# A change to a kernel

A Trainium2 kernel in raw Bass. Each change is traced through the code before it is run; then its result is given, and at the end why.

## The inputs

From the reference program:

~~~python
D_MODEL = 1024
BATCH = 1
SEQ = 256
DEPTH = 1
D_MIX = D_MODEL
D_CONV = D_MIX // 2
CONV_GROUPS = 8
D_GLA = D_MIX - D_CONV
GLA_HEADS = 4
HEAD_V = D_GLA // GLA_HEADS
HEAD_K = HEAD_V // 2
D_GLA_K = GLA_HEADS * HEAD_K
GATE_RANK = 16
GATE_NORMALIZER = 16.0
CHUNK = 64
D_FF = 2816
CONV_WIDTH = 3
EPS = 1e-6
SPLIT_SIZES = (D_CONV, D_CONV, D_CONV,
               D_GLA_K, D_GLA_K, D_GLA, D_GLA,
               GATE_RANK, GATE_RANK)
D_IN = sum(SPLIT_SIZES)
QBLK = 128
P_DIM = 256
MLA_HEADS = 8
Q_LORA = 256
KV_LORA = 128
NOPE_D = 64
ROPE_D = 32
V_D = 64
ROPE_THETA = 10000.0
ML_HEADS = 4
ML_HD = 128
ML_W = ML_HEADS * ML_HD
CONV_K = 4
MIX_W = MLA_HEADS * V_D + ML_W
IN_W = Q_LORA + KV_LORA + ROPE_D + ML_W + ML_W + ML_HEADS + ML_HEADS
N_GROUPS = 4
EXPERTS_PER_GROUP = 8
N_EXPERTS = N_GROUPS * EXPERTS_PER_GROUP
TOP_K = 2
D_EXPERT = 256
MOE_BLK = 128
_drawn_inputs = setup_inputs
def setup_inputs(seed=0):
    out = dict(first_inputs(seed))
    for name, value in second_inputs(seed + 1).items():
        if name != "x":
            out[name + "_2"] = value
    return out
def setup_inputs(seed=0):
    import zlib
    import numpy as np
    out = dict(_drawn_inputs(seed))
    spreads = {}
    factors = {'gate_bias_fwd': 2.871,
     'gate_bias_bwd': 2.804,
     'q_norm_g_2': 8.0,
     'kv_norm_g_2': 7.984,
     'conv_b_2': 3.882,
     'b_igate_2': 64.0,
     'mh_norm_g_2': 13.791,
     'ml_skip_2': 24.863,
     'b_router_group_2': 64.0,
     'b_router_expert_2': 42.057,
     'norm_ple_g_2': 64.0,
     'norm_ffn_g_2': 6.189}
    for name, (base, spread) in spreads.items():
        noise = np.random.default_rng([zlib.crc32(name.encode()), seed]).standard_normal(out[name].shape)
        drawn = base * np.exp(spread * noise) if base else spread * noise
        out[name] = jnp.asarray(drawn.astype(out[name].dtype))
    for name, factor in factors.items():
        out[name] = (out[name] * factor).astype(out[name].dtype)
    return out
~~~

## The kernel

This version passes the check below. Parts that the changes do not touch are left out, as marked.

~~~python
from contextlib import ExitStack
import numpy as np
import concourse.bass as bass
from concourse import mybir
F32 = mybir.dt.float32
F32R = mybir.dt.float32r
BF16 = mybir.dt.bfloat16
I32 = mybir.dt.int32
ALU = mybir.AluOpType
ACT = mybir.ActivationFunctionType
AX = mybir.AxisListType.X
P = 128
SEQ = 256
TB = SEQ // P
D = 1024
KD = D // P
# ... lines 17 to 26 left out
A_HEADS = 8
NOPE, ROPE, VD = 64, 32, 64
QL, KVL = 256, 128
HQ = NOPE + ROPE
A_SCALE = 1.0 / float(np.sqrt(NOPE + ROPE))
THETA = 10000.0
M_HEADS = 4
C2_KR, C2_XM, C2_Z, C2_I = QL + KVL, QL + KVL + ROPE, QL + KVL + ROPE + 512, QL + KVL + ROPE + 1024
N_EXP, N_GRP, EPG, F_EXP = 32, 4, 8, 256
COLS = 4
CAP = P // COLS
# ... lines 38 to 42 left out
UNIT = 4096
SLOTS = 6
# ... lines 45 to 50 left out
def build(nc, a, out):
    with ExitStack() as ctx:
        sems = {}
        STEPS = {
# ... lines 55 to 75 stand in the diff
        shared = {}
        for group, steps in STEPS.items():
# ... lines 78 to 81 left out
        def at(name, n):
            return n + shared[name][1] if name in shared else n
        def sig(name):
            name = shared[name][0] if name in shared else name
            if name not in sems:
                sems[name] = ctx.enter_context(nc.semaphore(name))
            return sems[name]
        def sb(name, shape, dt=F32):
            return ctx.enter_context(nc.sbuf_tensor(name, shape, dt))
        ps = ctx.enter_context(nc.psum_tensor("ps", [P, 8, 512], F32))
        x_tok = sb("x_tok", [P, TB, D])
        hh_at = -(-nc.sbuf_base // 32) * 32
        hh = sb("hh", [P, 2 * TB * D])
        hn = hh[:, 0:TB * D].rearrange("p (b d) -> p b d", b=TB)
        hT = hh[:, TB * D:2 * TB * D].rearrange("p (k t) -> p k t", k=KD)
        W_at = -(-nc.sbuf_base // 32) * 32
        W = sb("W", [P, SLOTS * UNIT])
# ... lines 99 to 101 left out
        ident = sb("ident", [P, P])
        ones = sb("ones", [P, P])
# ... lines 104 to 124 left out
        off = [0]
        def take(n):
            o = off[0]
            off[0] += n
            assert off[0] <= NAR, off
            return arena[:, o:o + n]
        def v3(t, a_):
            return t.rearrange("p (a b) -> p a b", a=a_)
        def v4(t, a_, b_):
            return t.rearrange("p (a b c) -> p a b c", a=a_, b=b_)
# ... lines 135 to 168 left out
        off[0] = 0
        iot = take(SEQ)
# ... lines 171 to 181 stand in the diff
        sel4 = v3(take(512), 4)
# ... lines 183 to 189 stand in the diff
        FRONT = NAR - 4 * UNIT
        assert off[0] <= FRONT
        off[0] = FRONT
# ... lines 193 to 196 left out
        KEEP = off[0]
        assert (arena_at // 4 + KEEP) % 8 == 0
        w_up_hl = [v4(t, 4, KD) for t in split_pair("w_up", arena_at, KEEP, 4096)]
        uact_hl = [v4(t, 2, 2) for t in split_pair("uact", arena_at, KEEP + 8192, 1024)]
        hT_hl = [v3(t, KD) for t in split_pair("hT", W_at, 0, 2048)]
# ... lines 202 to 212 stand in the diff
        assert off[0] <= KEEP + UNIT
        off[0] = KEEP + UNIT
        cT = v3(take(768), 3)
# ... lines 216 to 218 left out
        assert off[0] <= KEEP + 2 * UNIT
        off[0] = KEEP + 2 * UNIT
# ... lines 221 to 223 left out
        hmt = v3(take(1024), 2)
        assert off[0] <= NAR
        off[0] = FRONT
        qTa = v3(take(2048), A_HEADS)
        v2 = v3(take(1024), 2)
        gat = v3(take(6 * 128 + 256), 4)
        assert off[0] <= KEEP
        sP = [v3(hn[:, 0, 512 * q:512 * q + 512], 2) for q in range(2)]
# ... lines 232 to 235 left out
        amx = [small[:, 8 + 2 * q:10 + 2 * q] for q in range(2)]
        asum = [small[:, 12 + 2 * q:14 + 2 * q] for q in range(2)]
# ... lines 238 to 245 stand in the diff
        rint = take(16).bitcast(I32)
        TEMP = off[0]
# ... lines 248 to 291 left out
        w_down = a["w_down"][0].rearrange("(k p) n -> p k n", p=P)
# ... lines 293 to 297 left out
        dense_low = [rounded(f"dense_low{s}", W_at, s * UNIT, UNIT) for s in RAW]
        dense_high = [rounded(f"dense_high{s}", W_at, s * UNIT, UNIT) for s in HIGH]
# ... lines 300 to 309 stand in the diff
        wpg = [ring(NCHUNK + 1 + h).rearrange("p (k n) -> p k n", k=KD) for h in range(2)]
        def panel(n):
            s = RAW[n % 4] * UNIT
            return W[:, s:s + UNIT].rearrange("p (k n) -> p k n", k=KD)
# ... lines 314 to 317 left out
        U = [W[:, s * UNIT:(s + 1) * UNIT].rearrange("p (k g n) -> p k g n", k=KD, g=2) for s in (2, 3)]
        DN = [W[:, 4 * UNIT + s * 2048:4 * UNIT + (s + 1) * 2048].rearrange("p (i n) -> p i n", i=2) for s in (0, 1)]
        KV_AT = (((5, 0), (1, 0), (5, 256)), ((0, 0), (6, 0), (0, 256)))
# ... lines 321 to 324 left out
        def _(sp):
# ... lines 326 to 341 left out
            def load_down(i, s):
                sp.dma_start(DN[s], w_down[:, bass.ds(i * 2, 2), :]).then_inc(sig(f"down_landed{s}"), 16)
# ... lines 344 to 350 left out
            def reload(i, q):
                sp.wait_ge(sig("up_low"), i * 8 + 4 * q + 4)
# ... lines 353 to 368 stand in the diff
                reload(i, 0)
                reload(i, 1)
            reload(NPAIR // 2 - 1, 0)
# ... lines 372 to 378 stand in the diff
            sp.dma_start(wm[:, 2], a["w_mv_2"][0].rearrange("h d e -> d h e")).then_inc(sig("wm_landed"), 16)
            sp.dma_start(PAN[4], w_o[:, :, 0:512]).then_inc(sig("wo0_landed"), 16)
# ... lines 381 to 416 left out
        def _(pool):
# ... lines 418 to 435 left out
                               base=CH - 1, pattern=[[0, 2], [0, CH]], channel_multiplier=-1).then_inc(sig("mask_cut"), 1)
            pool.affine_select(out=mask2[:, :, CH:P], in_=mask2[:, :, CH:P], compare_op=ALU.is_ge, fill=0.0,
# ... lines 438 to 450 stand in the diff
                      allow_small_or_imprecise_dtypes=True).then_inc(sig("cleared2"), 1)
            pool.wait_ge(sig("cleared2"), n + 1)
            pool.affine_select(out=sel4[0:4], in_=sel4[0:4], compare_op=ALU.not_equal, fill=-1.0, base=0,
                               pattern=[[-1, 4], [0, P]], channel_multiplier=1).then_inc(sig("const2"), 1)
            pool.wait_ge(sig("const2"), 1)
            pool.affine_select(out=cmask[:, 0:P], in_=cmask[:, 0:P], compare_op=ALU.is_ge, fill=NEG, base=0,
                               pattern=[[1, P]], channel_multiplier=-1).then_inc(sig("const2"), 1)
            pool.wait_ge(sig("const2"), 2)
            pool.affine_select(out=ustrict, in_=ustrict, compare_op=ALU.is_gt, fill=0.0, base=0,
                               pattern=[[1, P]], channel_multiplier=-1).then_inc(sig("const2"), 1)
# ... lines 461 to 484 stand in the diff
            def link(ins, count=[0]):
                count[0] += 1
                ins.then_inc(sig("act_chain"), 1)
                act.wait_ge(sig("act_chain"), count[0])
            act.dma_start(prow[0:NROW, :], a["rows"]).then_inc(sig("rows_landed"), 16)
            act.dma_start(frow3, a["conv_ffn"][0].rearrange("t (r c) -> r t c", c=P)).then_inc(sig("frow_landed"), 16)
            def norm(r, halves=range(TB)):
                for b in halves:
# ... lines 493 to 500 left out
                    act.activation(stat[:, 4 * r + 2 + b:4 * r + 3 + b], stat[:, 4 * r + b:4 * r + b + 1], ACT.Sqrt,
                                   bias=epsc[:]).then_inc(sig("std_ready"), 1)
            def post_norm(r):
                for b in range(TB):
# ... lines 505 to 508 left out
                    act.activation(stat[:, c + 2:c + 3], stat[:, c:c + 1], ACT.Sqrt,
                                   bias=epsc[:]).then_inc(sig("ystd_ready"), 1)
# ... lines 511 to 591 left out
            def conv_mlp(p, q, h, more=True):
# ... lines 593 to 598 left out
                for g, c in ((0, cgt[q]), (1, cvt[q])):
                    for i in range(2):
                        w = cwp[q][:, 6 * g + 3 * i + 1:6 * g + 3 * i + 2]
                        act.activation(c[:, i, :], ps[:, 2 * q + g, 256 * i:256 * i + 256], ACT.Copy,
                                       scale=w).then_inc(sig("centre_done"), 1)
                act.wait_ge(sig(f"down_landed{q}"), h * 16 + 16)
                for i in range(2):
                    if not (isinstance(p, int) and p == 0):
                        act.wait_ge(sig("down_used"), p * 2 + i)
                    act.copy(w_dn_hl[0][:, i], DN[q][:, i]).then_inc(sig("down_high"), 1)
# ... lines 609 to 611 left out
                act.copy(uact_hl[0][:, q], uact[q]).then_inc(sig("uact_high"), 1)
# ... lines 613 to 618 left out
            conv_mlp(NPAIR - 2, 1, NPAIR // 2 - 1)
# ... lines 620 to 625 stand in the diff
                    c = 48 + 2 * b + (o > 0)
# ... lines 627 to 639 stand in the diff
            for h in range(2):
                act.wait_ge(sig("z2_done"), at("z2_done", h + 1))
                act.activation(szT[:, 2 * h:2 * h + 2, :], v3(ps[:, 2 + h, :], 2), ACT.Silu).then_inc(sig("sz_ready"), 1)
            for h in range(M_HEADS):
                act.wait_ge(sig("conv2_done"), at("conv2_done", h + 1))
# ... lines 645 to 651 stand in the diff
            for b in range(TB):
                act.wait_ge(sig("v2_done"), at("v2_done", b + 1))
                act.copy(v2[:, b, :], ps[:, b, :]).then_inc(sig("v2_ready"), 1)
            act.wait_ge(sig("ucol_ready"), at("ucol_ready", 1))
            act.activation(ufl, ufl, ACT.Exp, scale=-1.0).then_inc(sig("floor_ready"), 1)
            for h in range(2):
                act.wait_ge(sig("mq_done"), at("mq_done", h + 1))
                act.copy(mqT[:, 2 * h:2 * h + 2, :], v3(ps[:, 6 + h, :], 2)).then_inc(sig("mq_ready"), 1)
            for h in range(2):
                act.wait_ge(sig("mk_done"), at("mk_done", h + 1))
                act.mul(mkT[:, 2 * h:2 * h + 2, :], v3(ps[:, h, :], 2), float(P) ** -0.5).then_inc(sig("mk_ready"), 1)
            for b in range(TB):
                act.wait_ge(sig("mv_done"), at("mv_done", b + 1))
                act.copy(vext[:, b, :, 0:128], v3(ps[:, 3 - b, :], 4)).then_inc(sig("mv_ready"), 1)
# ... lines 666 to 668 left out
            for i in range(2 * 4 + 2):
                if i < 8:
                    b = i % 2
                    nk = P * (b + 1)
                    act.wait_ge(sig("s_ready"), i + 1)
                    for hh in range(2):
                        act.activation(sP[i % 2][:, hh, 0:nk], sP[i % 2][:, hh, 0:nk], ACT.Exp,
                                       bias=amx[i % 2][:, hh:hh + 1], accum_out=asum[i % 2][:, hh:hh + 1])\
# ... lines 677 to 683 left out
                if i >= 2 and i % 2 == 1:
                    hp = (i - 2) // 2
# ... lines 686 to 735 left out
        def _(dve):
            def link(ins, count=[0]):
                count[0] += 1
                ins.then_inc(sig("dve_chain"), 1)
                dve.wait_ge(sig("dve_chain"), count[0])
# ... lines 741 to 841 left out
            for tap in range(3):
                for t in range(4):
# ... lines 844 to 847 left out
                    else:
                        ins = dve.scalar_tensor_tensor(cv[:, t, :], src, w, cv[:, t, :], ALU.mult, ALU.add)
# ... lines 850 to 892 left out
            def conv_mlp(p, q, h, more=True):
# ... lines 894 to 911 left out
                for i in range(2):
                    dve.wait_ge(sig("down_high"), p * 2 + i + 1)
                    dve.tensor_tensor(w_dn_hl[1][:, i], DN[q][:, i], w_dn_hl[0][:, i].bitcast(F32),
                                      ALU.subtract).then_inc(sig("down_low"), 1)
# ... lines 916 to 929 left out
            conv_mlp(NPAIR - 2, 1, NPAIR // 2 - 1)
# ... lines 931 to 958 stand in the diff
                for n, o in ((QL, 0), (KVL, QL)):
# ... lines 960 to 978 stand in the diff
            dve.tensor_tensor(gb, gb, gz, ALU.add).then_inc(sig("gates_ready"), 1)
            for h in range(M_HEADS):
                dve.wait_ge(sig("xm_ready"), at("xm_ready", h // 2 + 1))
                for tap in range(4):
                    w = par_c("conv_w_2", 4 * tap + h)
                    src = xmT[:, h, tap:tap + 256]
                    if tap == 0:
                        link(dve.tensor_scalar(xcT[:, h, :], src, w, None, ALU.mult))
                    elif tap < 3:
                        link(dve.scalar_tensor_tensor(xcT[:, h, :], src, w, xcT[:, h, :], ALU.mult, ALU.add))
# ... lines 989 to 1011 stand in the diff
            for h in range(M_HEADS):
                dve.wait_ge(sig("negM_done"), at("negM_done", h // 2 + 1))
                m = ps[:, 4 + h // 2, 256 * (h % 2):256 * (h % 2) + 256]
                dve.scalar_tensor_tensor(wexp[:, h, 0:256], m, ucol[:, h:h + 1], cmask, ALU.add, ALU.add)\
                   .then_inc(sig("warg_half"), 1)
                dve.scalar_tensor_tensor(wexp[:, h, 256:384], m[:, 128:256], ucol[:, 4 + h:5 + h], cmask[:, 0:P],
# ... lines 1018 to 1020 left out
            def softmax_in(i):
                b = i % 2
                nk = P * (b + 1)
                dve.wait_ge(sig("s_done"), i + 1)
# ... lines 1025 to 1032 stand in the diff
                dve.wait_ge(sig("e_ready"), 2 * i + 2)
                link(dve.reciprocal(asum[i % 2], asum[i % 2]))
                dve.tensor_tensor(sP[i % 2][:, :, 0:nk], sP[i % 2][:, :, 0:nk],
                                  asum[i % 2].unsqueeze(2).broadcast_to([P, 2, nk]), ALU.mult).then_inc(sig("p_ready"), 1)
# ... lines 1037 to 1212 left out
        def _(pe):
# ... lines 1214 to 1306 left out
            for b in range(TB):
                for h in range(HEADS):
                    j, hh = divmod(h, 2)
# ... lines 1310 to 1312 left out
                for c in (2 * b, 2 * b + 1):
                    r = 64 * (c % 2)
                    for d in range(2):
# ... lines 1316 to 1318 left out
                        for h in range(HEADS):
                            j, hh = divmod(h, 2)
# ... lines 1321 to 1385 left out
                last.then_inc(sig("y_done"), 1)
# ... lines 1387 to 1413 stand in the diff
                    for i in range(2):
                        for k in range(KD):
                            last = pe.matmul(ps[:, banks[h], 256 * i:256 * i + 256], pan[:, k, (2 * h + i) * P:(2 * h + i + 1) * P],
# ... lines 1417 to 1423 stand in the diff
            pe.wait_ge(sig("cn_ready"), at("cn_ready", 4))
            for b in range(TB):
# ... lines 1426 to 1464 stand in the diff
            pe.wait_ge(sig("v2_done"), at("v2_done", 2))
            pe.sem_inc(sig("uq_used"), 1)
            pe.wait_ge(sig("gates_ready"), at("gates_ready", 1))
            pe.wait_ge(sig("qn_ready"), at("qn_ready", 4))
            pe.wait_ge(sig("qr_ready"), at("qr_ready", 4))
# ... lines 1470 to 1473 left out
            last.then_inc(sig("gT_done"), 1)
# ... lines 1475 to 1498 left out
            for i in range(10):
                if i < 8:
                    hp, b = divmod(i, 2)
                    nk = P * (b + 1)
                    if i >= 2:
                        pe.wait_ge(sig("s_ready"), i - 1)
                    else:
# ... lines 1506 to 1512 stand in the diff
                if i < 8 and i % 2 == 0:
# ... lines 1514 to 1519 left out
                    pe.matmul(ps[:, 6, 256:384], mkT[:, h, P:SEQ], mqT[:, h, P:SEQ], start=True, stop=True).then_inc(sig("qk_done"), 1)
# ... lines 1521 to 1541 left out
                if i >= 2:
                    g = i - 2
                    hp, b = divmod(g, 2)
# ... lines 1545 to 1637 left out
            def turn(n):
# ... lines 1639 to 1688 left out
            for b in range(TB):
                pe.wait_ge(sig("hT_ready"), 4 * 4 + 2 * b + 2)
                for half in range(2):
                    landed_chunk(NCHUNK + 1 + half)
                    for k in range(KD):
                        last = pe.matmul(ps[:, 4 + 2 * b + half, :], hT[:, k, b * P:(b + 1) * P], wpg[half][:, k, :],
# ... lines 1695 to 1701 stand in the diff
def kernel(**inputs):
    import numpy as _np
# ... lines 1704 to 1708 left out
    laid_out = {name: inputs[name] for name in _INS}
    laid_out["rows"] = _np.concatenate([_np.asarray(inputs[name]).reshape(-1, P) for name, _ in ROWS])
    up = _np.concatenate([_np.asarray(inputs[name])[0] for name in ("w_gate_e_2", "w_up_e_2")], axis=2)
    up = up.reshape(NGRP8, COLS, UPC, 2, P, 2 * F_EXP).transpose(0, 2, 4, 1, 3, 5).reshape(NGRP8, UPC, P, UNIT)
    down = _np.asarray(inputs["w_down_e_2"])[0].reshape(NGRP8, COLS, DNC, P, D).transpose(0, 2, 3, 1, 4).reshape(NGRP8, DNC, P, UNIT)
# ... lines 1714 to 1719 stand in the diff
        args[name] = nc.dram_tensor(f"in_{name}_dram", a.shape, _mybir.dt.from_np(a.dtype), kind="ExternalInput").ap()
    out = nc.dram_tensor("out_0_dram", (1, SEQ, D), F32, kind="ExternalOutput").ap()
# ... lines 1722 to 1724 left out
~~~

## The check

Each version is built for the chip and then run in the instruction-level simulator with its race detector on. The run must end, and the outputs must be finite and agree with the reference within bounds. A version can fail by a data race, a semaphore race, a deadlock, NaN or inf, wrong values, a read of memory that it has not written, or a refusal by the build. The simulator fills memory that was never written with NaN and refuses most reads of bytes that still belong to an earlier tile.

## Change 1, to the kernel above

~~~diff
--- before.py
+++ after.py
@@ -55,21 +55,20 @@
             "pe_mix1": (("lr_done", 1), ("q_done", 1), ("pre_done", 2), ("k_done", 1), ("v_done", 2), ("gc_done", 2),
                         ("scores_done", 4), ("kot_done", 2), ("gv_done", 2), ("kv_done", 3), ("gb_done", 2),
                         ("o_done", 2), ("go_done", 2), ("onT_done", 2)),
-            "pe_mix2": (("icol_done", 1), ("c_done", 2), ("if_done", 1), ("kr_done", 1), ("xm_done", 2), ("cT_done", 2),
-                        ("z2_done", 2), ("qa_done", 4), ("ka_done", 4), ("v2_done", 2), ("gT_done", 1), ("negM_done", 2),
+            "pe_mix2": (("c_done", 2), ("xm_done", 2), ("cT_done", 2), ("turned_done", 1), ("z2_done", 2), ("qa_done", 4), ("ka_done", 4), ("v2_done", 2), ("gT_done", 1), ("negM_done", 2),
                         ("mq_done", 2), ("mk_done", 2), ("mv_done", 2)),
             "pe_route": (("hmT_done", 2), ("y2_done", 2), ("logits_done", 1), ("pT_done", 1), ("rank_done", 1)),
             "act_mix1": (("lr_ready", 1), ("q_ready", 1), ("ln_ready", 1), ("k_ready", 1), ("v_ready", 2),
                          ("exp_ready", 4), ("gc_ready", 2), ("kot_ready", 2), ("gb_ready", 2),
                          ("osq_ready", 1), ("ostd_ready", 1), ("sgo_ready", 2)),
-            "act_mix2": (("cstd_ready", 1), ("gln_ready", 1), ("cs_ready", 2), ("xm_ready", 2), ("sz_ready", 2),
+            "act_mix2": (("cs_ready", 1), ("cstd_ready", 1), ("gln_ready", 1), ("xm_ready", 2), ("sz_ready", 2),
                          ("xc_ready", 4), ("qn_ready", 4), ("kn_ready", 4), ("v2_ready", 2), ("floor_ready", 1),
                          ("mq_ready", 2), ("mk_ready", 2), ("mv_ready", 2), ("wexp_ready", 4)),
             "dve_mix1": (("z_ready", 2), ("rest_half", 1), ("cum_ready", 1), ("qk_ready", 6), ("PT_ready", 4),
                          ("m_ready", 2), ("conv_a", 9), ("ya_ready", 1), ("oms_ready", 1), ("on_ready", 2),
                          ("yb_ready", 2)),
-            "dve_mix2": (("icol_ready", 1), ("cn_ready", 4), ("gz_ready", 2), ("cT_ready", 2), ("gates_ready", 1),
-                         ("conv2_done", 4), ("kr_ready", 1), ("qr_ready", 4), ("ucol_ready", 1)),
+            "dve_mix2": (("gz_ready", 1), ("cn_ready", 4), ("gk_ready", 4), ("cT_ready", 2), ("kr_ready", 1), ("csq_ready", 1),
+                         ("gi_ready", 1), ("gates_ready", 1), ("conv2_done", 4), ("qr_ready", 4), ("ucol_ready", 1)),
             "dve_route": (("hmn_ready", 8), ("ym_ready", 2), ("rt_clear", 2), ("pT_ready", 1), ("gsub_ready", 1),
                           ("msub_ready", 1), ("sel_ready", 1)),
         }
@@ -171,11 +170,11 @@
         ustrict = take(P)
         wr = v3(take(288), KD)
         brt = take(36)
-        bif = take(2)
-        sgn = take(1)
-        icol = take(1)
-        invrow = take(32)
-        wif = v3(take(64), KD)
+        bif = take(8)
+        invf = take(16)
+        quarter = v3(take(32), 2)
+        pos = take(2)
+        off[0] += -off[0] % 8
         cwp = [take(12) for _ in range(2)]
         bns = v3(take(48), 8)
         ROUTE = off[0]
@@ -183,7 +182,6 @@
         cmask = take(256)
         amask = take(256)
         onesr = take(256)
-        posi = onesr
         ptok = v3(take(512), 2)
         PTOK = off[0] - 512
         frow3 = hn[0:44, 0, 0:3 * P].rearrange("r (t c) -> r t c", t=3)
@@ -202,11 +200,16 @@
         w_dn_hl = [v3(t, 2) for t in split_pair("w_down", W_at, UNIT, 2048)]
         assert KEEP + 8192 + 2048 <= NAR
         off[0] = KEEP
-        cosT = take(256)
-        sinT = take(256)
+        csq = take(256)
+        off[0] += 256
         region = take(1536)
-        krw = v3(region[:, 0:256], KD)
-        uqw = region[:, 256:768].rearrange("p (k h c) -> p k h c", k=2, h=A_HEADS)
+        ang, turns, arg, sc = (v4(region[:, 64 * n:64 * n + 64], TB, 2) for n in range(4))
+        trig = v3(region[:, 256:384], TB)
+        krt = v3(region[:, 384:512], TB)
+        kro = [v4(region[:, 512 + 64 * n:576 + 64 * n], TB, 2) for n in range(2)]
+        ift = v3(region[:, 640:656], TB)
+        flog = v3(region[:, 656:664], TB)
+        ptk = region[:, 664:666]
         cn = v3(region[:, 768:1536], 2)
         wexp = v3(region, 4)
         kTa = v3(take(2048), A_HEADS)
@@ -238,8 +241,6 @@
         hden = small[:, 16:18]
         mmv = v3(small[:, 18:34], 8)
         mstd = small[:, 34:42]
-        ang, angr = hmt[:, 0, 0:256], hmt[:, 0, 256:512]
-        rtb = [hmt[:, 1, 0:512], hmt[:, 0, 0:512]]
         off[0] = ROUTE
         RK = v3(take(64), 2)
         WK = v3(take(64), 2)
@@ -300,10 +301,10 @@
         w_in2 = a["w_in_2"][0].rearrange("(k p) n -> p k n", p=P)
         w_o = a["w_o_2"][0].rearrange("(k p) n -> p k n", p=P)
         w_pg = a["w_ple_gate_2"][0].rearrange("(k p) n -> p k n", p=P)
-        wA = W[:, 5 * UNIT:6 * UNIT][:, 0:KD * 416].rearrange("p (k n) -> p k n", k=KD)
+        wA = W[:, 5 * UNIT:6 * UNIT][:, 0:KD * 424].rearrange("p (k n) -> p k n", k=KD)
         PAN = [W[:, s * UNIT:(s + 1) * UNIT].rearrange("p (k n) -> p k n", k=KD) for s in range(SLOTS)]
-        uq = W[:, 2 * UNIT:2 * UNIT + 1536].rearrange("p (k n) -> p k n", k=2)
-        ukv = W[:, 2 * UNIT + 1536:2 * UNIT + 2560]
+        uq = W[:, 2 * UNIT:2 * UNIT + 2048].rearrange("p (k n) -> p k n", k=2)
+        ukv = W[:, 2 * UNIT + 2048:2 * UNIT + 3072]
         wm = W[:, 3 * UNIT:3 * UNIT + 1536].rearrange("p (m h e) -> p m h e", m=3, h=M_HEADS)
         w_moe = a["w_moe"]
         wple = ring(PLE_AT)[:, 0:2048].rearrange("p (k n) -> p k n", k=2)
@@ -353,16 +354,15 @@
                 load_up(i * 2 + q + 2, q)
                 sp.wait_ge(sig("down_low"), i * 4 + 2 * q + 2)
                 load_down(i * 2 + q + 2, q)
-            sp.dma_start(wA, w_in2[:, :, 0:416]).then_inc(sig("a2_landed"), 16)
+            sp.dma_start(wA, a["w_a2"]).then_inc(sig("a2_landed"), 16)
             sp.wait_ge(sig("x_ready"), 2)
-            for dst, src in ((wif, w_in2[:, :, C2_I:C2_I + 8]),
-                             (wr[:, :, 0:N_GRP], a["w_router_group_2"][0].rearrange("(k p) n -> p k n", p=P)),
+            for dst, src in ((wr[:, :, 0:N_GRP], a["w_router_group_2"][0].rearrange("(k p) n -> p k n", p=P)),
                              (wr[:, :, N_GRP:36], a["w_router_expert_2"][0].rearrange("(k p) n -> p k n", p=P)),
                              (brt[:, 0:N_GRP], a["b_router_group_2"][0:1, :].broadcast_to([P, N_GRP])),
                              (brt[:, N_GRP:36], a["b_router_expert_2"][0:1, :].broadcast_to([P, N_EXP])),
-                             (bif[0:4, 0:1], a["b_igate_2"][0:1, :].rearrange("a h -> h a")),
-                             (bif[0:4, 1:2], a["b_fgate_2"][0:1, :].rearrange("a h -> h a")),
-                             (posi[64:96, :].bitcast(I32), a["positions_2"][0:1, :].broadcast_to([ROPE, SEQ])),
+                             (bif[:, 0:4], a["b_igate_2"][0:1, :].broadcast_to([P, M_HEADS])),
+                             (bif[:, 4:8], a["b_fgate_2"][0:1, :].broadcast_to([P, M_HEADS])),
+                             (pos.bitcast(I32), a["pos_tok"]),
                              (ptok, a["p_2"][0, 0].rearrange("(b p) c -> p b c", p=P))):
                 sp.dma_start(dst, src).then_inc(sig("small_landed"), 16)
             with sp.Fori(0, NPAIR // 2 - 1) as i:
@@ -372,7 +372,7 @@
             sp.wait_ge(sig("mlp_done"), 1)
             sp.dma_start(PAN[0], w_in2[:, :, C2_XM:C2_XM + 512]).then_inc(sig("xm_landed"), 16)
             sp.dma_start(PAN[1], w_in2[:, :, C2_Z:C2_Z + 512]).then_inc(sig("zw_landed"), 16)
-            sp.dma_start(uq, a["w_uq_2"][0].rearrange("(k p) n -> p k n", p=P)).then_inc(sig("uq_landed"), 16)
+            sp.dma_start(uq, a["w_uq_tok"]).then_inc(sig("uq_landed"), 16)
             sp.dma_start(ukv, a["w_ukv_2"][0]).then_inc(sig("uq_landed"), 16)
             sp.dma_start(wm[:, 0], a["w_mq_2"][0].rearrange("h d e -> d h e")).then_inc(sig("wm_landed"), 16)
             sp.dma_start(wm[:, 1], a["w_mk_2"][0].rearrange("h d e -> d h e")).then_inc(sig("wm_landed"), 16)
@@ -438,13 +438,13 @@
                                base=-CH, pattern=[[0, 2], [0, CH]], channel_multiplier=1).then_inc(sig("mask_cut"), 1)
             pool.wait_ge(sig("x_ready"), 2)
             n = 0
-            for t, v in ((sel4, 0.0), (cmask, 0.0), (amask, 0.0), (sgn[64:96, :], 1.0), (ustrict, 1.0), (onesr[0:4], 1.0)):
+            for t, v in ((sel4, 0.0), (cmask, 0.0), (amask, 0.0), (ustrict, 1.0), (onesr[0:4], 1.0), (quarter[:, 0, :], 0.0), (quarter[:, 1, :], 0.25)):
                 pool.memset(t, v).then_inc(sig("cleared2"), 1)
                 n += 1
                 pool.wait_ge(sig("cleared2"), n)
             for i in range(ROPE // 2):
                 inv = float(np.float32(1.0) / np.float32(np.float32(THETA) ** (np.float32(2 * i) / np.float32(ROPE))))
-                pool.memset(invrow[0:1, i:ROPE:ROPE // 2], inv).then_inc(sig("cleared2"), 1)
+                pool.memset(invf[:, i:i + 1], inv).then_inc(sig("cleared2"), 1)
                 n += 1
                 pool.wait_ge(sig("cleared2"), n)
             pool.iota(iot, pattern=[[1, SEQ]], base=0, channel_multiplier=0,
@@ -461,24 +461,13 @@
             pool.wait_ge(sig("const2"), 3)
             pool.memset(amask[0:64, P + CH:2 * P], NEG).then_inc(sig("const2"), 1)
             pool.wait_ge(sig("const2"), 4)
-            pool.memset(sgn[64:80, :], -1.0).then_inc(sig("const2"), 1)
-            pool.wait_ge(sig("const2"), 5)
             pool.wait_ge(sig("mlp_done"), 1)
             pool.memset(xmT[:, :, 0:3], 0.0).then_inc(sig("edges_ready"), 1)
             pool.wait_ge(sig("edges_ready"), 1)
             pool.memset(vext[:, :, :, 128:129], 1.0).then_inc(sig("edges_ready"), 1)
             pool.wait_ge(sig("edges_ready"), 2)
-            pool.wait_ge(sig("a2_landed"), 16)
-            for o, i in ((0, 16), (16, 0)):
-                pool.tensor_copy(krw[:, :, o:o + 16], wA[:, :, C2_KR + i:C2_KR + i + 16]).then_inc(sig("krw_ready"), 1)
-            pool.wait_ge(sig("uq_landed"), 32)
-            uqh = uq.rearrange("p k (h c) -> p k h c", h=A_HEADS)
-            for o, i in ((0, 16), (16, 0)):
-                for k in range(2):
-                    pool.tensor_copy(uqw[:, k, :, o:o + 16], uqh[:, k, :, NOPE + i:NOPE + i + 16]).then_inc(sig("uqw_ready"), 1)
             pool.wait_ge(sig("kr_ready"), at("kr_ready", 1))
-            pool.wait_ge(sig("uqw_ready"), 4)
-            pool.tensor_copy(kTa[64:96, 1:A_HEADS, :], kTa[64:96, 0:1, :].broadcast_to([ROPE, A_HEADS - 1, SEQ]))\
+            pool.tensor_copy(kTa[64:128, 1:A_HEADS, :], kTa[64:128, 0:1, :].broadcast_to([2 * ROPE, A_HEADS - 1, SEQ]))\
                 .then_inc(sig("krope_spread"), 1)
         @block.scalar
         def _(act):
@@ -620,6 +609,8 @@
             conv_mlp(NPAIR - 1, 0, NPAIR // 2, more=False)
             post_norm(1)
             norm(2)
+            act.wait_ge(sig("ang_ready"), 1)
+            act.activation(sc, arg, ACT.Sin).then_inc(sig("cs_ready"), 1)
             act.wait_ge(sig("c_done"), at("c_done", 2))
             for b in range(TB):
                 for n, o in ((QL, 0), (KVL, QL)):
@@ -627,13 +618,10 @@
                     link(act.activation(junk[:, 0:n], ps[:, 2 + b, o:o + n], ACT.Square, scale=float(n) ** -0.5,
                                         accum_out=stat[:, c:c + 1]))
             act.activation(stat[:, 48:52], stat[:, 48:52], ACT.Sqrt, bias=epsc[:]).then_inc(sig("cstd_ready"), 1)
-            act.wait_ge(sig("gz_ready"), at("gz_ready", 2))
-            link(act.activation(gat[0:4, 2, :], gat[0:4, 1, :], ACT.Abs))
-            link(act.activation(gat[0:4, 2, :], gat[0:4, 2, :], ACT.Exp, scale=-1.0))
-            act.activation(gat[0:4, 2, :], gat[0:4, 2, :], ACT.Ln, bias=1.0).then_inc(sig("gln_ready"), 1)
-            act.wait_ge(sig("ang_ready"), 1)
-            act.activation(cosT[64:96, :], cosT[64:96, :], ACT.Sin).then_inc(sig("cs_ready"), 1)
-            act.activation(sinT[64:96, :], sinT[64:96, :], ACT.Sin, scale=sgn[64:96, :]).then_inc(sig("cs_ready"), 1)
+            act.wait_ge(sig("gz_ready"), at("gz_ready", 1))
+            link(act.activation(flog, ift[:, :, 4:8], ACT.Abs))
+            link(act.activation(flog, flog, ACT.Exp, scale=-1.0))
+            act.activation(flog, flog, ACT.Ln, bias=1.0).then_inc(sig("gln_ready"), 1)
             for h in range(2):
                 act.wait_ge(sig("xm_done"), at("xm_done", h + 1))
                 act.copy(xmT[:, 2 * h:2 * h + 2, 3:259], v3(ps[:, 6 + h, :], 2)).then_inc(sig("xm_ready"), 1)
@@ -645,7 +633,7 @@
                 act.activation(xcT[:, h, :], xcT[:, h, :], ACT.Silu, bias=par_c("conv_b_2", h)).then_inc(sig("xc_ready"), 1)
             for hp in range(4):
                 act.wait_ge(sig("qa_done"), at("qa_done", hp + 1))
-                act.copy(qTa[0:64, 2 * hp:2 * hp + 2, :], v3(ps[0:64, 2 * (hp % 2), :], 2)).then_inc(sig("qn_ready"), 1)
+                act.mul(qTa[0:64, 2 * hp:2 * hp + 2, :], v3(ps[0:64, hp, :], 2), A_SCALE).then_inc(sig("qn_ready"), 1)
             for hp in range(4):
                 act.wait_ge(sig("ka_done"), at("ka_done", hp + 1))
                 act.copy(kTa[0:64, 2 * hp:2 * hp + 2, :], v3(ps[0:64, 4 + hp, :], 2)).then_inc(sig("kn_ready"), 1)
@@ -931,28 +919,27 @@
             conv_mlp(NPAIR - 1, 0, NPAIR // 2, more=False)
             post_norm(1)
             norm(2, "norm_mix_g_2")
-            R0, R1 = 64, 96
-            dve.wait_ge(sig("small_landed"), 16 * 9)
-            dve.wait_ge(sig("icol_done"), at("icol_done", 1))
-            dve.tensor_copy(icol[R0:R1], ps[R0:R1, 7, 0:1]).then_inc(sig("icol_ready"), 1)
-            dve.wait_ge(sig("icol_ready"), at("icol_ready", 1))
-            link(dve.tensor_copy(ang[R0:R1, :], posi[R0:R1, :].bitcast(I32)))
-            link(dve.tensor_scalar(ang[R0:R1, :], ang[R0:R1, :], icol[R0:R1], None, ALU.mult))
+            dve.wait_ge(sig("small_landed"), 16 * 8)
+            dve.wait_ge(sig("const2"), 4)
             TWO_PI = 2 * np.pi
             HI = 6.28125
             LO = float(TWO_PI - HI)
             MAGIC = 12582912.0
             LIM = 3.1415925
-            for dst, turn in ((sinT, 0.0), (cosT, 0.25)):
-                t = dst[R0:R1, :]
-                link(dve.tensor_scalar(t, ang[R0:R1, :], float(1 / TWO_PI), turn, ALU.mult, ALU.add))
-                link(dve.tensor_scalar(t, t, MAGIC, MAGIC, ALU.add, ALU.subtract))
-                link(dve.scalar_tensor_tensor(angr[R0:R1, :], t, -HI, ang[R0:R1, :], ALU.mult, ALU.add))
-                link(dve.scalar_tensor_tensor(t, t, -LO, angr[R0:R1, :], ALU.mult, ALU.add))
-                if turn:
-                    link(dve.tensor_scalar(t, t, float(np.pi / 2), None, ALU.add))
-                link(dve.tensor_scalar(t, t, LIM, -LIM, ALU.min, ALU.max))
+            each = quarter.unsqueeze(1).broadcast_to([P, TB, 2, ROPE // 2])
+            link(dve.tensor_copy(ptk, pos.bitcast(I32)))
+            link(dve.tensor_tensor(ang, ptk.unsqueeze(2).unsqueeze(3).broadcast_to([P, TB, 2, ROPE // 2]),
+                                   invf.unsqueeze(1).unsqueeze(1).broadcast_to([P, TB, 2, ROPE // 2]), ALU.mult))
+            link(dve.scalar_tensor_tensor(turns, ang, float(1 / TWO_PI), each, ALU.mult, ALU.add))
+            link(dve.tensor_scalar(turns, turns, MAGIC, MAGIC, ALU.add, ALU.subtract))
+            link(dve.scalar_tensor_tensor(arg, turns, -HI, ang, ALU.mult, ALU.add))
+            link(dve.scalar_tensor_tensor(arg, turns, -LO, arg, ALU.mult, ALU.add))
+            link(dve.tensor_scalar(arg[:, :, 1, :], arg[:, :, 1, :], float(np.pi / 2), None, ALU.add))
+            link(dve.tensor_scalar(arg, arg, LIM, -LIM, ALU.min, ALU.max))
             dve.sem_inc(sig("ang_ready"), 1)
+            dve.wait_ge(sig("c_done"), at("c_done", 2))
+            dve.tensor_tensor(ift, ps[:, 2:4, QL + KVL + ROPE:QL + KVL + ROPE + 8], bif.unsqueeze(1).broadcast_to([P, TB, 8]),
+                              ALU.add).then_inc(sig("gz_ready"), 1)
             dve.wait_ge(sig("cstd_ready"), at("cstd_ready", 1))
             link(dve.reciprocal(stat[:, 48:52], stat[:, 48:52]))
             for b in range(TB):
@@ -960,19 +947,37 @@
                     c = 48 + 2 * b + (o > 0)
                     dve.tensor_scalar(cn[:, b, o:o + n], ps[:, 2 + b, o:o + n], stat[:, c:c + 1], None,
                                       ALU.mult).then_inc(sig("cn_ready"), 1)
+            dve.wait_ge(sig("cs_ready"), at("cs_ready", 1))
+            half = [TB, 2, ROPE // 2]
+            kr = ps[:, 2:4, QL + KVL:QL + KVL + ROPE].rearrange("p b (n c) -> p b n c", n=2)
+            sin, cos = (sc[:, :, n:n + 1, :].broadcast_to([P] + half) for n in range(2))
+            link(dve.tensor_tensor(kro[0], kr, cos, ALU.mult))
+            for n in range(2):
+                link(dve.tensor_tensor(kro[1][:, :, n, :], kr[:, :, 1 - n, :], sc[:, :, 0, :], ALU.mult))
+            for n, op in ((0, ALU.subtract), (1, ALU.add)):
+                dve.tensor_tensor(krt.rearrange("p b (d n c) -> p b d n c", d=2, n=2)[:, :, :, n, :],
+                                  kro[0][:, :, n:n + 1, :].broadcast_to([P] + half),
+                                  kro[1][:, :, n:n + 1, :].broadcast_to([P] + half), op).then_inc(sig("gk_ready"), 1)
+            tq = trig.rearrange("p b (d n c) -> p b d n c", d=2, n=2)
+            dve.tensor_scalar(tq[:, :, 0], cos, A_SCALE, None, ALU.mult).then_inc(sig("gk_ready"), 1)
+            for n, sign in ((0, -A_SCALE), (1, A_SCALE)):
+                ins = dve.tensor_scalar(tq[:, :, 1, n, :], sc[:, :, 0, :], sign, None, ALU.mult)
+                if n == 0:
+                    link(ins)
+            ins.then_inc(sig("gk_ready"), 1)
+            dve.wait_ge(sig("gln_ready"), at("gln_ready", 1))
+            dve.scalar_tensor_tensor(ift[:, :, 4:8], ift[:, :, 4:8], 0.0, flog, ALU.min, ALU.subtract).then_inc(sig("flog_ready"), 1)
             gi, gz, gl, gb = (gat[0:4, n, :] for n in range(4))
-            dve.wait_ge(sig("if_done"), at("if_done", 1))
-            for n in range(2):
-                dve.tensor_scalar(gat[0:4, n, :], ps[0:4, 5, 256 * n:256 * n + 256], bif[0:4, n:n + 1], None,
-                                  ALU.add).then_inc(sig("gz_ready"), 1)
             for b in range(TB):
                 dve.wait_ge(sig("cT_done"), at("cT_done", b + 1))
                 dve.tensor_tensor(cT[:, :, b * P:(b + 1) * P], v3(ps[:, b, 0:384], 3),
                                   par_c("q_norm_g_2", 0, 3).unsqueeze(2).broadcast_to([P, 3, P]), ALU.mult)\
                    .then_inc(sig("cT_ready"), 1)
-            dve.wait_ge(sig("gz_ready"), at("gz_ready", 2))
-            dve.wait_ge(sig("gln_ready"), at("gln_ready", 1))
-            link(dve.scalar_tensor_tensor(gz, gz, 0.0, gl, ALU.min, ALU.subtract))
+            dve.wait_ge(sig("turned_done"), at("turned_done", 1))
+            dve.tensor_copy(kTa[64:128, 0, :], ps[64:128, 4, 0:256]).then_inc(sig("kr_ready"), 1)
+            dve.tensor_copy(csq[64:128, :], ps[64:128, 4, 256:512]).then_inc(sig("csq_ready"), 1)
+            dve.tensor_copy(gat[0:4, 0:2, :], v3(ps[0:4, 5, :], 2)).then_inc(sig("gi_ready"), 1)
+            dve.wait_ge(sig("gi_ready"), at("gi_ready", 1))
             link(dve.tensor_tensor_scan(gb, onesr[0:4], gz, 0.0, ALU.mult, ALU.add))
             link(dve.tensor_tensor(gi, gi, gb, ALU.subtract))
             link(dve.tensor_tensor_scan(gz, onesr[0:4], gi, 0.0, ALU.mult, ALU.max))
@@ -989,23 +994,10 @@
                     else:
                         dve.scalar_tensor_tensor(xcT[:, h, :], src, w, xcT[:, h, :], ALU.mult, ALU.add)\
                            .then_inc(sig("conv2_done"), 1)
-            def rope(dst, plain, swapped, n, signal):
-                c, s_ = (v[R0:R1, :].unsqueeze(1).broadcast_to([ROPE, n, SEQ]) for v in (cosT, sinT))
-                link(dve.tensor_tensor(rt[0], plain, c, ALU.mult))
-                link(dve.tensor_tensor(rt[1], swapped, s_, ALU.mult))
-                dve.tensor_tensor(dst, rt[0], rt[1], ALU.add).then_inc(sig(signal), 1)
-                dve.wait_ge(sig(signal), at(signal, rope_n.setdefault(signal, 0) + 1))
-                rope_n[signal] += 1
-            rope_n = {}
-            dve.wait_ge(sig("cs_ready"), at("cs_ready", 2))
-            dve.wait_ge(sig("kr_done"), at("kr_done", 1))
-            rt = [v3(t[R0:R1, 0:256], 1) for t in rtb]
-            rope(kTa[R0:R1, 0:1, :], v3(ps[R0:R1, 4, 0:256], 1), v3(ps[R0:R1, 4, 256:512], 1), 1, "kr_ready")
-            rt = [v3(t[R0:R1, :], 2) for t in rtb]
             for hp in range(4):
                 dve.wait_ge(sig("qa_done"), at("qa_done", hp + 1))
-                bank = 2 * (hp % 2)
-                rope(qTa[R0:R1, 2 * hp:2 * hp + 2, :], v3(ps[R0:R1, bank, :], 2), v3(ps[R0:R1, bank + 1, :], 2), 2, "qr_ready")
+                dve.tensor_tensor(qTa[64:128, 2 * hp:2 * hp + 2, :], v3(ps[64:128, hp, :], 2),
+                                  csq[64:128, :].unsqueeze(1).broadcast_to([2 * ROPE, 2, SEQ]), ALU.mult).then_inc(sig("qr_ready"), 1)
             dve.wait_ge(sig("gT_done"), at("gT_done", 1))
             link(dve.tensor_copy(ucol, ps[:, 2, 0:8]))
             dve.tensor_copy(ufl, ps[:, 2, 8:16]).then_inc(sig("ucol_ready"), 1)
@@ -1025,8 +1017,8 @@
                 if i >= 2:
                     dve.wait_ge(sig("pt_done"), i - 1)
                 m = amask[:, P:2 * P] if b == 0 else amask
-                link(dve.scalar_tensor_tensor(sP[i % 2][:, :, 0:nk], v3(ps[:, i % 2, 0:2 * nk], 2), A_SCALE,
-                                              m.unsqueeze(1).broadcast_to([P, 2, nk]), ALU.mult, ALU.add))
+                link(dve.tensor_tensor(sP[i % 2][:, :, 0:nk], v3(ps[:, i % 2, 0:2 * nk], 2),
+                                       m.unsqueeze(1).broadcast_to([P, 2, nk]), ALU.add))
                 dve.tensor_reduce(amx[i % 2], sP[i % 2][:, :, 0:nk], AX, ALU.max, negate=True).then_inc(sig("s_ready"), 1)
             def softmax_out(i):
                 nk = P * (i % 2 + 1)
@@ -1387,27 +1379,13 @@
             pe.wait_ge(sig("y_done"), 4)
             pe.sem_inc(sig("mlp_done"), 2)
             norm(2)
-            pe.wait_ge(sig("small_landed"), 16 * 9)
-            pe.wait_ge(sig("const2"), 5)
-            pe.matmul(ps[64:96, 7, 0:1], invrow[0:1, :], ones[0:1, 0:1], start=True, stop=True).then_inc(sig("icol_done"), 1)
             pe.wait_ge(sig("a2_landed"), 16)
             for b in range(TB):
                 for k in range(KD):
-                    last = pe.matmul(ps[:, 2 + b, 0:QL + KVL], hT[:, k, b * P:(b + 1) * P], wA[:, k, 0:QL + KVL],
+                    last = pe.matmul(ps[:, 2 + b, 0:424], hT[:, k, b * P:(b + 1) * P], wA[:, k, :],
                                      start=(k == 0), stop=(k == KD - 1))
                 last.then_inc(sig("c_done"), 1)
-            for n in range(2):
-                for k in range(KD):
-                    last = pe.matmul(ps[0:4, 5, 256 * n:256 * n + 256], wif[:, k, 4 * n:4 * n + 4], hT[:, k, :],
-                                     start=(k == 0), stop=(k == KD - 1))
-            last.then_inc(sig("if_done"), 1)
-            pe.wait_ge(sig("krw_ready"), 2)
-            for n in range(2):
-                for k in range(KD):
-                    w = wA[:, k, C2_KR:C2_KR + ROPE] if n == 0 else krw[:, k, :]
-                    last = pe.matmul(ps[64:96, 4, 256 * n:256 * n + 256], w, hT[:, k, :], start=(k == 0), stop=(k == KD - 1))
-            last.then_inc(sig("kr_done"), 1)
-            pe.wait_ge(sig("kr_done"), at("kr_done", 1))
+            pe.wait_ge(sig("c_done"), at("c_done", 2))
             pe.sem_inc(sig("a2_used"), 1)
             def tiles(pan, banks, rhs, signal):
                 for h in range(2):
@@ -1417,7 +1395,6 @@
                                              rhs[:, k, :], start=(k == 0), stop=(k == KD - 1))
                     last.then_inc(sig(signal), 1)
             pe.wait_ge(sig("xm_landed"), 16)
-            pe.wait_ge(sig("icol_ready"), at("icol_ready", 1))
             tiles(PAN[0], (6, 7), hT, "xm_done")
             pe.wait_ge(sig("xm_done"), at("xm_done", 2))
             pe.sem_inc(sig("xm_used"), 1)
@@ -1426,39 +1403,40 @@
                 for k in range(3):
                     last = pe.transpose(ps[:, b, k * P:(k + 1) * P], cn[:, b, k * P:(k + 1) * P], ident[:])
                 last.then_inc(sig("cT_done"), 1)
+            pe.wait_ge(sig("gk_ready"), at("gk_ready", 4))
+            for b in range(TB):
+                for n, t in ((0, krt), (1, trig)):
+                    pe.matmul(ps[64:128, 4, 256 * n + b * P:256 * n + (b + 1) * P], t[:, b, :], ident[:], start=True, stop=True)
+            pe.wait_ge(sig("flog_ready"), 1)
+            for b in range(TB):
+                for n in range(2):
+                    last = pe.transpose(ps[0:4, 5, 256 * n + b * P:256 * n + (b + 1) * P], ift[:, b, 4 * n:4 * n + 4], ident[:])
+            last.then_inc(sig("turned_done"), 1)
             pe.wait_ge(sig("zw_landed"), 16)
             tiles(PAN[1], (2, 3), hT, "z2_done")
             pe.wait_ge(sig("z2_done"), at("z2_done", 2))
             pe.sem_inc(sig("zw_used"), 1)
             pe.wait_ge(sig("cT_ready"), at("cT_ready", 2))
             pe.wait_ge(sig("uq_landed"), 32)
-            pe.wait_ge(sig("uqw_ready"), 4)
             for hp in range(4):
-                bank = 2 * (hp % 2)
-                if hp >= 2:
-                    pe.wait_ge(sig("qn_ready"), at("qn_ready", hp - 1))
-                    pe.wait_ge(sig("qr_ready"), at("qr_ready", hp - 1))
-                elif hp == 1:
+                if hp == 2:
                     pe.wait_ge(sig("sz_ready"), at("sz_ready", 2))
                 for hh in range(2):
                     h = 2 * hp + hh
                     for k in range(2):
-                        pe.matmul(ps[0:HQ, bank, 256 * hh:256 * hh + 256], uq[:, k, h * HQ:(h + 1) * HQ], cT[:, k, :],
-                                  start=(k == 0), stop=(k == 1))
-                    for k in range(2):
-                        last = pe.matmul(ps[64:96, bank + 1, 256 * hh:256 * hh + 256], uqw[:, k, h, :], cT[:, k, :],
+                        last = pe.matmul(ps[:, hp, 256 * hh:256 * hh + 256], uq[:, k, h * P:(h + 1) * P], cT[:, k, :],
                                          start=(k == 0), stop=(k == 1))
                 last.then_inc(sig("qa_done"), 1)
             for hp in range(4):
-                free = (("kr_ready", 1), ("gz_ready", 2), ("xm_ready", 1), ("xm_ready", 2))[hp]
+                free = (("csq_ready", 1), ("gi_ready", 1), ("xm_ready", 1), ("xm_ready", 2))[hp]
                 pe.wait_ge(sig(free[0]), at(*free))
                 for hh in range(2):
                     h = 2 * hp + hh
                     last = pe.matmul(ps[0:NOPE, 4 + hp, 256 * hh:256 * hh + 256], ukv[:, h * P:h * P + NOPE], cT[:, 2, :],
                                      start=True, stop=True)
                 last.then_inc(sig("ka_done"), 1)
-            pe.wait_ge(sig("qn_ready"), at("qn_ready", 3))
-            pe.wait_ge(sig("qr_ready"), at("qr_ready", 3))
+            pe.wait_ge(sig("qn_ready"), at("qn_ready", 2))
+            pe.wait_ge(sig("qr_ready"), at("qr_ready", 2))
             for b in range(TB):
                 pe.matmul(ps[:, b, :], cT[:, 2, b * P:(b + 1) * P], ukv.rearrange("p (h c) -> p h c", h=A_HEADS)[:, :, NOPE:P],
                           start=True, stop=True).then_inc(sig("v2_done"), 1)
@@ -1506,7 +1484,7 @@
                         pe.wait_ge(sig("mk_ready"), at("mk_ready", i + 1))
                     for hh in range(2):
                         h = 2 * hp + hh
-                        last = pe.matmul(ps[:, i % 2, nk * hh:nk * hh + nk], qTa[0:HQ, h, b * P:(b + 1) * P], kTa[0:HQ, h, 0:nk],
+                        last = pe.matmul(ps[:, i % 2, nk * hh:nk * hh + nk], qTa[:, h, b * P:(b + 1) * P], kTa[:, h, 0:nk],
                                          start=True, stop=True)
                     last.then_inc(sig("s_done"), 1)
                 h = i // 2
@@ -1695,7 +1673,7 @@
                                          start=(k == 0), stop=(k == KD - 1))
                     last.then_inc(sig("pg_done"), 1)
 _INS = ["x", "norm_mix_post", "norm_ffn_post", "w_in", "gate_up_fwd", "gate_up_bwd", "w_out", "w_up",
-        "conv_ffn", "w_down", "p_2", "positions_2", "w_in_2", "w_uq_2", "w_ukv_2", "w_mq_2", "w_mk_2", "w_mv_2",
+        "conv_ffn", "w_down", "p_2", "w_in_2", "w_ukv_2", "w_mq_2", "w_mk_2", "w_mv_2",
         "b_igate_2", "b_fgate_2", "w_o_2", "w_router_group_2", "b_router_group_2", "w_router_expert_2",
         "b_router_expert_2", "w_ple_2", "w_ple_gate_2",
         "final_norm_g_2"]
@@ -1714,6 +1692,12 @@
     laid_out["w_moe"] = _np.concatenate([up, down], axis=1)
     lr = _np.asarray(inputs["w_in"])[0][:, C_LR:C_LR + 32].reshape(KD, P, 32).transpose(1, 0, 2)
     laid_out["w_lr"] = _np.concatenate([lr[:, :, 0:16], lr[:, :, 0:16], lr[:, :, 16:32]], axis=2)
+    w2 = _np.asarray(inputs["w_in_2"])[0]
+    laid_out["w_a2"] = _np.concatenate([w2[:, 0:C2_XM], w2[:, C2_I:C2_I + 8]], axis=1).reshape(KD, P, C2_XM + 8).transpose(1, 0, 2)
+    uq = _np.asarray(inputs["w_uq_2"])[0].reshape(2, P, A_HEADS, HQ)
+    h = HQ - ROPE // 2
+    laid_out["w_uq_tok"] = _np.concatenate([uq, uq[:, :, :, h:HQ], uq[:, :, :, NOPE:h]], axis=3).transpose(1, 0, 2, 3).reshape(P, 2, A_HEADS * P)
+    laid_out["pos_tok"] = _np.asarray(inputs["positions_2"]).reshape(TB, P).T
     for name, value in laid_out.items():
         a = _np.ascontiguousarray(value)
         arrays[f"in_{name}_dram"] = a
~~~

### Trace

1. Hunks in order.
- STEPS: pe_mix2 drops icol/if/kr_done and adds turned_done. act_mix2 now starts with cs_ready 1. dve_mix2 gains gk, csq and gi, with gz_ready 1.
- Arena: bif 8, invf 16, quarter 32 and pos 2 replace bif/sgn/icol/invrow/wif; `off` is rounded to 8.
- KEEP: csq, 256 skipped, and `region` cut into ang, turns, arg, sc, trig, krt, kro, ift, flog, ptk.
- W: wA is 424 wide, uq is 2×1024, ukv sits at +2048.
- SP: new sources w_a2, w_uq_tok, pos_tok; eight small DMAs.
- Pool: new memsets, no swap copies, spread over 64 partitions.
- ACT: Sin moves first, the gate log goes to token layout, qTa is scaled.
- DVE: angles by token, ift, rotated k, trig, copies from banks 4 and 5, qTa by csq.
- PE: 424-column product, turns into banks 4/5, qa in banks 0-3, K=128 scores.
- Host: three new arrays; w_uq_2 and positions_2 leave `_INS`.

2. Do the shared counts match program order? DVE issues gz 1, cn 4, gk (two krt, one cos, one last sin) 4, cT 2, kr, csq, gi, gates, conv2 4, qr 4, ucol: the order of the new dict. ACT issues cs, cstd, gln, xm, and so on. PE issues c 2, xm 2, cT 2, turned 1, z2, qa, ka, v2. All three agree, and flog_ready is a separate semaphore.

3. Do the waits have enough increments? The SP tuple holds wr twice, brt twice, bif twice, pos and ptok: 8, matching `16 * 8`. const2 gets three selects and one memset: 4, matching DVE's wait. PE lost its own waits on small_landed and const2, but its wait `cn_ready` 4 follows DVE's waits on both, so later reads of sel4, ustrict and ptok stay ordered. Absolute waits on these semaphores in left-out lines cannot be seen.

4. Is there a cycle? DVE raises ang_ready with no help from PE's mix2. ACT takes it, gives cs_ready, then waits c_done. DVE waits c_done, gives gz, waits cstd, gives cn, waits cs, gives gk, waits gln, gives flog, then waits cT_done. PE after c_done does xm, waits cn 4, does cT, waits gk 4 and flog, then turned. Every producer stands ahead of its consumer.

5. Space. The small names take 58 plus at most 7 floats where 100 stood. csq 256 + 256 + region 1536 + kTa 2048 = 4096 = UNIT, so the assert holds. Inside region, sc ends at 256, trig at 384, krt at 512, kro at 640, ift at 656, flog at 664, ptk at 666; cn starts at 768. wA is 3392 of slot 5's 4096 floats. uq 2048 + ukv 1024 is 3072 of slot 2. During the MLP the printed views put hT pairs in slot 0, w_down pairs in slot 1, U in 2 and 3 and DN in 4, so slot 5 is free for the early w_a2 load.

6. Are new bytes written before the first read? invf and quarter are memset with a wait each before const2 reaches 4; bif and pos come with small_landed. kTa and qTa are now read on all 128 partitions: rows 0-63 come from kn/qn, rows 64-127 from the copy, the Pool spread over heads 1-7, and the csq product. All eight heads are filled.

7. Is the arithmetic right? ang is position times invf; turns adds 0 or 0.25 before rounding, and the n=1 half adds π/2, so sc holds sin then cos. kro[1] half n is k half 1-n times sin; subtract for n=0 and add for n=1 give the rotation, duplicated over d. trig holds cos, cos, -sin, +sin, all times A_SCALE. w_uq_tok appends columns 80:96 then 64:80, the swapped halves. Rows 64-95 plus 96-127 therefore sum to rotated q dot rotated k. The nope rows get A_SCALE from `act.mul`, and softmax drops it: scaled once.

8. Gates: w_a2 columns 416:424 are C2_I's eight, i then f. The log sigmoid min(f,0) - ln(1+exp(-|f|)) is formed in ift, then both halves are transposed into `ps[0:4, 5]`. gi takes the first 256 columns and gz the second, as the scans want. pos_tok's `reshape(TB, P).T` gives token b·128+p, matching the rows of c.

9. Same-engine reads on VectorE: the Trainium skill says the pipeline drain alone does not make a read-after-write safe. kro is linked before krt. csq is read by the qr products with no wait of its own name, but `at("gi_ready", 1)` is one above csq's value on the same semaphore, so that wait covers it. The two sin writes touch different columns; the last increments gk after the first is linked.

10. PSUM reuse. z2 overwrites banks 2 and 3 after gk 4, past the kr and cn reads. qa banks 0 and 1 follow cT_ready 2; banks 2 and 3 follow sz_ready 2, waited at hp 2. v2 in banks 0 and 1 follows qn 2 and qr 2. ka's banks 4-7 wait on csq, gi, xm 1 and xm 2. During qa, ACT reads partitions 0:64 while DVE reads 64:128: different quadrants.

11. One overlap remains. After c_done 2, DVE's `ift` add reads `ps[:, 2:4, 416:424]` while ACT's Square reads `ps[:, 2 + b, ...]`. Nothing orders them; formerly DVE touched these banks only after cstd_ready. The Trainium skill's PSUM page says two engines reading one bank and quadrant at once collide on silicon, reads included. Would the check flag it? The bytes are disjoint and both are reads, so no value depends on order; only a detector modelling read-read bank conflicts would refuse. The printed lines do not show that it does, so this stays open as the main risk.

12. Operand rules. Each new DVE op has at most one PSUM tensor input; patterns have at most three free dims. kr and csq outputs start at partition 64, as does their PSUM source. The matmul `t[:, b, :]` against ident gives 64 rows at column start 64, and each start=True clears bits, not finished data. Pool touches only SBUF.

13. Weighing: counts, order, layout and algebra all close. The riskiest new access is the ift read beside ACT's squares; its data is safe because z2's overwrite waits `gk_ready` 4 and that count lies after gz on DVE. With no conflicting write found, a pass is the likelier forecast, with a bank-conflict report as the leading alternative.

Verdict before the run: it passes the check (chance of passing: 68 in 100).

### Result

The version failed with a data race.

~~~text
PsumBankConflict: PSUM bank conflict (core 0): Activation READ(ps) and the earlier DVE READ(ps) both use PSUM bank 2, partitions 0-31, and nothing orders them: the earlier instruction is DVE instruction #333 and engine Activation is only synchronized with DVE instructions through #332.
Prior Instruction I-1994 : DVE TensorTensor wait:S[pe_mix2]>=2 out=[dt.float32@arena_set+7936:[[19072, 128], [1, 16]]] in=[dt.float32@ps_set+1440:[[4096, 128], [512, 2], [1, 8]], dt.float32@arena_set+708:[[19072, 128], [0, 2], [1, 8]]] op=AluOpType.add  update:S[dve_mix2]++1
Current Instruction I-908 : ACT Activation wait:S[pe_mix2]>=2 out=[dt.float32@junk_set:[[1024, 128], [1, 256]], dt.float32@stat_set+48:[[64, 128], [1, 1]]] in=[dt.float32@ps_set+1024:[[4096, 128], [1, 256]], 0, 0.0625, 0] func=ActivationFunctionType.Square  update:S[act_chain]++1
~~~

## Trying a fix

Step 11 already names it. DVE instruction #333 is the `ift` add, released by `pe_mix2` at 2, and the ACT instruction is the first `Square`, released by the same count. Both read bank 2, partitions 0-31. DVE's `cstd_ready` wait stands one statement too late and must precede the add.

~~~diff
--- before.py
+++ after.py
@@ -938,8 +938,7 @@
             link(dve.tensor_scalar(arg, arg, LIM, -LIM, ALU.min, ALU.max))
             dve.sem_inc(sig("ang_ready"), 1)
-            dve.wait_ge(sig("c_done"), at("c_done", 2))
+            dve.wait_ge(sig("cstd_ready"), at("cstd_ready", 1))
             dve.tensor_tensor(ift, ps[:, 2:4, QL + KVL + ROPE:QL + KVL + ROPE + 8], bif.unsqueeze(1).broadcast_to([P, TB, 8]),
                               ALU.add).then_inc(sig("gz_ready"), 1)
-            dve.wait_ge(sig("cstd_ready"), at("cstd_ready", 1))
             link(dve.reciprocal(stat[:, 48:52], stat[:, 48:52]))
             for b in range(TB):
~~~

ACT raises `cstd_ready` after its linked squares, which follow its own wait for `c_done` 2, so the add then reads finished sums in banks that ACT has left. ACT waits for `gz_ready` only after raising `cstd_ready`, so no cycle appears, and the increments on `dve_mix2` keep their order. The later bank reuse in steps 9 and 10 still holds. The remaining risk is a fault in left-out lines or in values that the early stop hid. Chance of passing: 84 in 100.

The patched version failed with a data race.

~~~text
RaceCondition: Single-core race (core 0)
READ(arena) without proper synchronization with prior op WRITE(arena) which is Pool instruction #48, but this READ is only synchronized with Pool instructions through #47.
Prior Instruction I-547 :  PL Memset wait:S[mlp_done]>=1 out=[dt.float32@arena_set+11648:[[19072, 128], [259, 4], [1, 3]]] mode=Const constant=0  update:S[edges_ready]++1
Current Instruction I-2033 : DVE TensorScalarPtr wait:S[act_mix2]>=4 out=[dt.float32@arena_set+16000:[[19072, 128], [1, 256]]] in=[dt.float32@arena_set+11648:[[19072, 128], [1, 256]], dt.float32@par_set+44:[[128, 128], [1, 1]]] op0=AluOpType.mult reverse0=False op1=AluOpType.bypass reverse1=False apply_transpose=False is_tensor_scalar_addr=False is_scalar_tensor_tensor=False is_tensor_tensor_scan=False negate_second_output=False  update:S[dve_chain]++1
~~~

### A second try, on top of the first

The first fault is gone: the run passes the `ift` add and shows a second one. Pool instruction #48 clears `xmT[:, :, 0:3]` and raises only `edges_ready`. DVE's tap-0 product reads `xmT[:, h, 0:256]` at 11648 after `act_mix2` reaches 4, the first `xm_ready`, which orders only ACT's columns 3:259. Before the change, Pool raised `krw_ready` after both edge memsets, PE waited for `krw_ready` 2 before `kr_done` and the `xm_done` products, and `xm_ready` carried that order. Deleting the swap copies cut it. The memset of `vext[:, :, :, 128:129]` lost the same path to PE. The repair must give DVE `edges_ready` 2. Placed ahead of the `gates_ready` add, the wait serves the convolution and, through PE's printed wait for `gates_ready`, the `vext` column too.

~~~diff
--- before.py
+++ after.py
@@ -981,4 +981,5 @@
             link(dve.tensor_tensor(gi, gi, gb, ALU.subtract))
             link(dve.tensor_tensor_scan(gz, onesr[0:4], gi, 0.0, ALU.mult, ALU.max))
+            dve.wait_ge(sig("edges_ready"), 2)
             dve.tensor_tensor(gb, gb, gz, ALU.add).then_inc(sig("gates_ready"), 1)
             for h in range(M_HEADS):
~~~

Pool's two edge memsets depend only on `mlp_done` and earlier Pool work, so DVE's wait adds no cycle. Pool itself counts `edges_ready` to 1 and then 2, so 2 is reachable and exact. All four heads' convolutions follow the wait, and PE's later reads of `vext` follow `gates_ready`. No shared count changes. What remains is another order that ran through the removed Pool copies into left-out lines, or a value error in the new rotation. Chance of passing: 80 in 100.

The patched version passed the check.

The run confirms the patched version in the simulator, not on a chip. Both hunks cure by ordering. The `ift` add now waits for the squares of both banks, and `gates_ready` waits for both of Pool's edge memsets. The convolution needs only `edges_ready` 1. Count 2 serves the `vext` column, for which no run showed a fault, so that part of the patch is not proven necessary. The reads of `vext` stand in left-out lines, and Pool still raises `krope_spread` after both edge memsets, so another order may cover them. The first try names steps 9 and 10 for the bank reuse, but only step 10 treats it; step 9 is about VectorE's own reads. Nothing of the change is taken back.

## Why change 1 failed

The old DVE code touched banks 2 and 3 only after `cstd_ready`, which follows the squares; that wait protected these lines. The rule is the Trainium skill's, on its PSUM page: two engines in one bank and quadrant have to be ordered, reads against reads included, even at disjoint columns.

The second fault falls under a plain rule: a write by one engine has to be ordered before another engine's read of the same bytes, and a wait on one writer of a buffer covers its other writer only where that other write was itself ordered before the signal. `xm_ready` comes from ACT, which fills columns 3:259 of `xmT`; columns 0:3 are Pool's.

A chip would be harmed when the two bank reads overlap: the page measured ScalarE-read with VectorE-read raising the error on 20 of 20 executes, with colliding readers mostly getting wrong data.

The trace in hindsight. Step 11 found the exact pair and cited the right rule, but argued that "both are reads, so no value depends on order". That contradicts the page it cited, which reports wrong data from colliding reads. It left the detector's behaviour open as the main risk, but step 13 then called the read's data safe and forecast a pass because no conflicting write was found, though the rule needs no write.

No step visited the second gap, which the first try's run then showed as a race of its own. Step 6 listed first writers without `xmT`, and step 4 checked only for cycles, so step 13's claim that the order closes does not hold. Asking what the deleted `krw_ready` waits had ordered besides `krw` would have found it.

To carry over. When a change gives one engine a new access to a PSUM bank that another engine also accesses in the same quadrant, find the order between the two, even if both only read and the columns differ. When a block with waits is deleted, trace which other buffers those waits ordered.
